# A change to a kernel

A Trainium2 kernel in raw Bass. Each change is traced through the code before it is run; then its result is given, and at the end why.

## The inputs

From the reference program:

~~~python
D_MODEL = 2048
BATCH = 1
SEQ = 256
DEPTH = 2
N_A_LAYERS = DEPTH // 2
N_B_LAYERS = DEPTH - N_A_LAYERS
RWKV_HEAD = 64
RWKV_HEADS = D_MODEL // RWKV_HEAD
D_DECAY_LORA = max(32, int(round(1.8 * D_MODEL ** 0.5 / 32)) * 32)
D_AAA_LORA = max(32, int(round(1.8 * D_MODEL ** 0.5 / 32)) * 32)
D_GATE_LORA = max(32, int(round(0.6 * D_MODEL ** 0.8 / 32)) * 32)
GN_EPS = 64e-5
MOBA_HEAD_DIM = 128
MOBA_HEADS = D_MODEL // MOBA_HEAD_DIM
MOBA_BLOCK = 256
MOBA_TOPK = 3
MOBA_Q_CHUNK = 32
NEG = -1e30
D_FF = ((8 * D_MODEL // 3 + 255) // 256) * 256
ALPHA = (2 * DEPTH) ** 0.25
BETA = (8 * DEPTH) ** -0.25
LN_EPS = 1e-5
kernel_name = "yoco_rwkv7_moba_deepnorm"
_drawn_inputs = setup_inputs
def setup_inputs(seed: int = 0) -> dict:
    key = jax.random.key(seed)
    ks = iter(jax.random.split(key, 40))
    f32 = jnp.float32
    D, F, H, N = D_MODEL, D_FF, RWKV_HEADS, RWKV_HEAD
    A, Bn = N_A_LAYERS, N_B_LAYERS
    HD = MOBA_HEADS * MOBA_HEAD_DIM
    def dense(shape, fan_in, scale=1.0):
        return jax.random.normal(next(ks), shape, f32) * (scale * fan_in ** -0.5)
    def noise(shape, s):
        return jax.random.normal(next(ks), shape, f32) * s
    ratio = jnp.arange(D, dtype=f32) / (D - 1)
    w0_base = -6.0 + 5.0 * ratio ** 0.85 + 0.5
    return {
        "x": jax.random.normal(next(ks), (BATCH, SEQ, D), f32),
        "a_mix": jax.random.uniform(next(ks), (A, 6, D), f32, 0.1, 0.9),
        "a_w_r": dense((A, D, D), D),
        "a_w_k": dense((A, D, D), D),
        "a_w_v": dense((A, D, D), D),
        "a_w_o": dense((A, D, D), D, BETA),
        "a_w0": w0_base[None, :] + noise((A, D), 0.1),
        "a_w1": dense((A, D, D_DECAY_LORA), D, 0.1),
        "a_w2": dense((A, D_DECAY_LORA, D), D_DECAY_LORA, 0.1),
        "a_a0": noise((A, D), 0.1),
        "a_a1": dense((A, D, D_AAA_LORA), D, 0.1),
        "a_a2": dense((A, D_AAA_LORA, D), D_AAA_LORA, 0.1),
        "a_g1": dense((A, D, D_GATE_LORA), D),
        "a_g2": dense((A, D_GATE_LORA, D), D_GATE_LORA),
        "a_k_k": 0.85 + noise((A, D), 0.02),
        "a_k_a": 1.0 + noise((A, D), 0.02),
        "a_r_k": -0.04 + noise((A, H, N), 0.02),
        "a_lnx_w": 1.0 + noise((A, D), 0.02),
        "a_lnx_b": noise((A, D), 0.02),
        "kv_w_k": dense((D, HD), D),
        "kv_w_v": dense((D, HD), D),
        "b_w_q": dense((Bn, D, HD), D),
        "b_w_o": dense((Bn, HD, D), HD, BETA),
        "ffn_w_gate": dense((DEPTH, D, F), D),
        "ffn_w_up": dense((DEPTH, D, F), D),
        "ffn_w_down": dense((DEPTH, F, D), F, BETA),
        "ln1_w": 1.0 + noise((DEPTH, D), 0.02),
        "ln1_b": noise((DEPTH, D), 0.02),
        "ln2_w": 1.0 + noise((DEPTH, D), 0.02),
        "ln2_b": noise((DEPTH, D), 0.02),
    }
def setup_inputs(seed=0):
    import zlib
    import numpy as np
    out = dict(_drawn_inputs(seed))
    spreads = {}
    factors = {'a_w1': 8.0,
     'a_w2': 8.0,
     'a_a0': 5.771,
     'a_a1': 8.0,
     'a_a2': 8.0,
     'a_k_k': 8.0,
     'a_k_a': 8.0,
     'a_r_k': 7.811,
     'a_lnx_w': 8.0,
     'a_lnx_b': 8.0}
    for name, (base, spread) in spreads.items():
        noise = np.random.default_rng([zlib.crc32(name.encode()), seed]).standard_normal(out[name].shape)
        drawn = base * np.exp(spread * noise) if base else spread * noise
        out[name] = __import__('jax').numpy.asarray(drawn.astype(out[name].dtype))
    for name, factor in factors.items():
        out[name] = (out[name] * factor).astype(out[name].dtype)
    return out
~~~

## The kernel

This version passes the check below. Parts that the changes do not touch are left out, as marked.

~~~python
from contextlib import ExitStack
import numpy as np
import concourse.bass as bass
from concourse import mybir
F32 = mybir.dt.float32
F32R = mybir.dt.float32r
ALU = mybir.AluOpType
ACT = mybir.ActivationFunctionType
AX = mybir.AxisListType
P = 128
D = 2048
T = 256
TT = T // P
KT = D // P
NB = 512
NJ = D // NB
FF = 5632
FT = FF // P
FB = FF // NB
KC = 2
RING = 4
# ... lines 22 to 25 left out
CJ = KT // KC
# ... lines 27 to 30 left out
CHUNK = 64
# ... lines 32 to 38 left out
FILL = (
    {"inner1": 3, "outer1": 2, "inner2": 2, "state1": 3, "inner3": 2, "outer3": 3, "outer4": 2, "inner5": 3, "outer5": 4},
    SOME,
    {"state1": 1, "inner3": 1, "outer3": 2, "outer4": 2, "inner5": 4, "outer5": 4},
    SOME,
    SOME,
    {"state1": 2, "inner3": 2, "outer3": 3, "outer4": 2, "inner5": 3, "outer5": 4},
# ... lines 46 to 51 stand in the diff
ALPHA = float((2 * DEPTH) ** 0.25)
LN_EPS = 1e-5
GN_EPS = 64e-5
NEG = -1e30
SCALE = float(P) ** -0.5
DECAY = float(np.exp(-0.5))
# ... lines 58 to 60 left out
def constants():
# ... lines 62 to 77 left out
    cap = np.where(t <= s, 3e38, NEG / SCALE)
# ... lines 79 to 82 left out
PH = {}
# ... lines 84 to 87 left out
    PH[_name] = (_c, _j)
# ... lines 89 to 91 left out
class Count:
    def __init__(self, sem):
        self.sem, self.base, self.n = sem, 0, 0
# ... lines 95 to 99 left out
    def enter(self, i, per):
        self.start, self.per = self.n, per
        self.base = i * per + self.start
        self.n = 0
    def leave(self, trips):
        assert self.n == self.per, (self.n, self.per)
        self.base, self.n = 0, self.start + trips * self.per
def trunk(nc, x, rows, rwkv_rows, lora, w, consts, ln_rows, y):
    with ExitStack() as ctx:
        def sem(name):
            return ctx.enter_context(nc.semaphore(name))
        def sb(name, shape, dt=F32, stack=ctx):
            return stack.enter_context(nc.sbuf_tensor(name, shape, dt))
# ... lines 113 to 121 left out
        asm = [sb(f"asm{n}", [P, 3, 2, 2]) for n in range(2)]
# ... lines 123 to 126 left out
        whi = sb("whi", [P, RING, KC, NB], F32R)
        wlo = sb("wlo", [P, RING, KC, NB], F32R)
        with ExitStack() as early:
            a2t = sb("a2t", [P, 8192], stack=early)
        ahi = sb("ahi", [P, KT, T], F32R)
        alo = sb("alo", [P, KT, T], F32R)
        ident = sb("ident", [P, P])
# ... lines 134 to 136 left out
        with ExitStack() as early:
            big = sb("big", [P, 124 * 256], stack=early)
# ... lines 139 to 141 left out
        ps = ctx.enter_context(nc.psum_tensor("ps", [P, 8, NB], F32))
        def carve(base, at, *shape):
            n = int(np.prod(shape))
            v = base[:, at:at + n]
            if len(shape) == 1:
                return v
            names = "abcd"[:len(shape)]
            return v.rearrange(f"p ({' '.join(names)}) -> p {' '.join(names)}", **{q: n for q, n in zip(names[:-1], shape[:-1])})
        KB = 256
        K_ = carve(big, 0, TT, D)
        L_ = carve(big, 16 * KB, TT, D)
# ... lines 153 to 186 left out
        X, Z, XS = tmp("rec2", 2, 4 * CHUNK), tmp("rec2", 2, 4 * CHUNK), tmp("rec2", 4 * CHUNK)
# ... lines 188 to 190 left out
        S = tmp("a2t", 2, 3, CHUNK)
        PC = carve(pad_ring, 0, 3, 2, 4)
        y_sq = carve(big, 32 * KB, TT, 2 * P)
        parb, parw = carve(a2t, 28 * KB, 2, 2 * P), carve(a2t, 30 * KB, 2, 2 * P)
        g2p = [tmp("rec2", 2, 2 * P) for _ in range(3)]
        E = carve(big, 36 * KB, 2, TT, 2 * P)
        BH = (A_, K_)
        rk = carve(big, 32 * KB, NB)
        ntmp = carve(big, 36 * KB, TT, NB)
        rawf = raw[:].rearrange("p s k n -> p s (k n)").rearrange("p s (k n) -> p s k n", k=FK)
        H = carve(common, 0, TT, D)
        Zn = carve(common, 16 * KB, TT, D)
        hF = carve(a2t, KT * T, KT, T)
        gtmp = carve(common, 32 * KB, TT, NB)
        wb = carve(big, 40 * KB, 2, D)
        wb_last = carve(a2t, 0, 2, D)
# ... lines 207 to 213 stand in the diff
        cap = carve(big, 120 * KB, 3 * P)
        raw_landed = [sem(f"raw_landed{s}") for s in range(RING)]
        hi_done, split_done, chunk_used = sem("hi_done"), sem("split_done"), sem("chunk_used")
        bank_free = [sem("bank_free0"), sem("bank_free1")]
        x_in = [sem(f"x_in{b}") for b in range(NJ)]
        rows_in, g1_in, wa1_in, wa2_in, id_in = (sem(n) for n in ("rows_in", "g1_in", "wa1_in", "wa2_in", "id_in"))
        xt_made, xt_copied, xx_done, rows_made = (
            sem(n) for n in ("xt_made", "xt_copied", "xx_done", "rows_made"))
        lmix_done, lora1_made, lora1_copied, ones_set, lora2_made, lora2_copied = (
            sem(n) for n in ("lmix_done", "lora1_made", "lora1_copied", "ones_set", "lora2_made", "lora2_copied"))
        mix_done, mixhi_done, act_ready = sem("mix_done"), sem("mixhi_done"), sem("act_ready")
        dve_step = sem("dve_step")
        masks_in, h0_in, wb_in, cap_in = (sem(n) for n in ("masks_in", "h0_in", "wb_in", "cap_in"))
        cum_made, cum_read, decay_done, nat_done = (sem(n) for n in ("cum_made", "cum_read", "decay_done", "nat_done"))
        ix_set, iz_made, iz_set, ixt_made, ixt_set, first_set, moved = (
            sem(n) for n in ("ix_set", "iz_made", "iz_set", "ixt_made", "ixt_set", "first_set", "moved"))
        y_centred, y_squared = sem("y_centred"), sem("y_squared")
        names = ("tr_made arT_set bkT_set g_made g_set av_made av_set uhw_made uhw_set "
                 "post_made s_made s_set y_made y_set")
        lq = [{n: sem(f"lane{s}_{n}") for n in names.split()} for s in range(2)]
        zz_done, idle_set, y_normed, pool_step = (sem(n) for n in ("zz_done", "idle_set", "y_normed", "pool_step"))
        parb_in, parw_in = ([sem(f"{n}{s}") for s in range(2)] for n in ("parb_in", "parw_in"))
        g2_in = [sem(f"g2_in{s}") for s in range(3)]
        bonus_set, last_z = sem("bonus_set"), sem("last_z")
        npar_in, rk_in, sq_asked, sq_done = (sem(n) for n in ("npar_in", "rk_in", "sq_asked", "sq_done"))
        fill_landed = [sem(f"fill_landed{s}") for s in range(RING)]
        fill_used, fill_copied = sem("fill_used"), sem("fill_copied")
        ix_turned, xt_kept = sem("ix_turned"), sem("xt_kept")
        nk_done = sem("nk_done")
        gate_made, gate_kept = sem("gate_made"), sem("gate_kept")
        z_tr, z_tr_done = sem("z_tr"), sem("z_tr_done")
# ... lines 245 to 252 stand in the diff
        def _(sp):
            def chunk(c, s, src):
                if not isinstance(c, int) or c >= RING:
                    sp.wait_ge(split_done, c - (RING - 1))
                sp.dma_start(raw[:, s], src.rearrange("(k p) n -> p k n", p=P)).then_inc(raw_landed[s], 16)
            def stream(c0, mats, kt, col):
                for n, m in enumerate(mats):
                    for j in range(kt // KC):
                        c = n * (kt // KC) + j
                        chunk(c0 + c, c % RING, m[j * KC * P:(j + 1) * KC * P, col])
            def stream_first(c0, m):
                for ch in range(CJ):
                    if RING <= ch < RING + PLAIN:
                        sp.wait_ge(chunk_used, c0 + ch - RING + 1)
                    chunk(c0 + ch, ch % RING, m[ch * KC * P:(ch + 1) * KC * P, 0:NB])
            def blocks(c0, mats, kt, n, n0=0):
                per = len(mats) * kt // KC
                if per % RING:
                    with sp.Fori(0, n // 2) as i:
                        for b in range(2):
                            for j in range(kt // KC):
                                c = b * (kt // KC) + j
                                chunk(i * (2 * per) + (c0 + c), c % RING,
                                      mats[0][j * KC * P:(j + 1) * KC * P, bass.ds(i * (2 * NB) + (n0 + b) * NB, NB)])
                else:
                    with sp.Fori(0, n) as i:
                        stream(i * per + c0, mats, kt, bass.ds(i * NB + n0 * NB, NB))
# ... lines 280 to 288 left out
            for n in range(LATE * KT // FK):
                if n == RING:
                    sp.wait_ge(chunk_used, PH["wo"][0])
# ... lines 292 to 295 left out
                if n < RING:
                    sp.wait_ge(split_done, PH["wo"][0] - RING + n + 1)
# ... lines 298 to 303 left out
            blocks(PH["wo"][0], [w["o"]], KT, NJ)
            stream_first(PH["up0"][0], w["gate"][0])
            stream(PH["up0"][0] + CJ, [w["up"][0]], KT, slice(0, NB))
            blocks(PH["up0"][0] + 2 * CJ, [w["gate"][0], w["up"][0]], KT, FB - 1, 1)
            blocks(PH["down0"][0], [w["down"][0]], FT, NJ)
            stream_first(PH["kvq"][0], w["kv_k"])
# ... lines 310 to 316 stand in the diff
            blocks(PH["down1"][0], [w["down"][1]], FT, NJ)
            yv = y[0].rearrange("(t p) d -> p t d", p=P)
            for t in range(TT):
                for b in range(NJ):
                    cs = slice(b * NB, (b + 1) * NB)
                    sp.wait_ge(h_done, 3 * TT + t * NJ + b + 1)
# ... lines 323 to 325 left out
        def _(pool):
# ... lines 327 to 329 left out
            def wait_aside(k, ready, value):
                pool.wait_ge(ready, value)
                nc.gpsimd.tensor_tensor(idle[:, k:k + 1], idle[:, 0:1], idle[:, 0:1], ALU.mult)
            nc.gpsimd.dma_start(ident[:], consts[:, C_ID:C_ID + P]).then_inc(id_in, 16)
# ... lines 334 to 342 left out
            for dst, m, bias in ((w2, "w2", "w0"), (a2, "a2", "a0")):
                nc.gpsimd.dma_start(dst[0:LR], lora[m]).then_inc(wa2_in, 16)
                nc.gpsimd.dma_start(dst[LR:LR + 1], lora[bias]).then_inc(wa2_in, 16)
# ... lines 346 to 365 left out
            def then(k, ins):
                pstep.up(ins)
                wait_aside(k, pool_step, pstep.now())
# ... lines 369 to 380 left out
            def bonus(g):
                cs = slice(g * 2 * P, (g + 1) * 2 * P)
                def heads(m):
# ... lines 384 to 398 left out
            pool.wait_ge(chunk_used, PH["wo"][0])
# ... lines 400 to 421 left out
            nc.gpsimd.dma_start(H, xv).then_inc(h0_in, 16)
            lnw = lambda n: ln_rows[n // 2, n % 2].partition_broadcast(P)
            def load_wb(n, ready, value):
                pool.wait_ge(ready, value)
                nc.gpsimd.dma_start(wb, lnw(n)).then_inc(wb_in, 16)
# ... lines 427 to 451 stand in the diff
            return slice(n * CHUNK, (n + 1) * CHUNK)
        @block.tensor
        def _(pe):
            mm, tr = nc.tensor.matmul, nc.tensor.transpose
            def chunk(c, ch, parity, kt, hi, lo):
                s = (ch + (CF * parity if kt == FT else 0)) % RING
                pe.wait_ge(split_done, c + (ch + 1))
                for k2 in range(KC):
                    k = ch * KC + k2
                    for t in range(TT):
                        o, tok = ps[:, 2 * parity + t, :], slice(t * P, (t + 1) * P)
                        mm(o, hi[:, k, tok], whi[:, s, k2, :], start=(k == 0), stop=False)
                        mm(o, hi[:, k, tok], wlo[:, s, k2, :], start=False, stop=False)
                        last = mm(o, lo[:, k, tok], whi[:, s, k2, :], start=False, stop=(k == kt - 1))
                last.then_inc(chunk_used, 1)
            def job(c, u, parity, kt, hi, lo):
                pe.wait_ge(bank_free[parity], u + 1)
                for ch in range(kt // KC):
                    chunk(c, ch, parity, kt, hi, lo)
            def last_job(c, u, kt, hi, lo):
                per = kt // KC
                pe.wait_ge(bank_free[1], u + 1)
                for ch in range(per - RING):
                    chunk(c, ch, 1, kt, hi, lo)
                for t in range(TT):
                    tok = slice(t * P, (t + 1) * P)
                    for ch in range(per - RING, per):
                        s = (ch + (CF if kt == FT else 0)) % RING
                        if t == 0:
                            pe.wait_ge(split_done, c + ch + 1)
# ... lines 482 to 486 left out
                        if t == 1:
                            last.then_inc(chunk_used, 1)
# ... lines 489 to 510 left out
            def jobs(c0, j0, n, kt, hi, lo):
                per = kt // KC
                with pe.Fori(0, n // 2) as i:
                    for b in range(2):
                        job(i * (2 * per) + (c0 + b * per), i + j0 // 2, b, kt, hi, lo)
# ... lines 516 to 530 left out
            for n, (m, buf) in enumerate(((w1, L_), (a1, A_))):
                mx = buf.rearrange("p t (k n) -> p (t k) n", n=T)
# ... lines 533 to 537 left out
            mx = L_.rearrange("p t (k n) -> p (t k) n", n=T)
# ... lines 539 to 555 left out
            def at(g, a, h):
# ... lines 557 to 673 left out
            def state(g, c, aside=None):
# ... lines 675 to 680 left out
                for a in (1, 0):
# ... lines 682 to 691 left out
                    at = P if c == 1 else P + CHUNK
# ... lines 693 to 808 left out
            def normed_job(n, name):
# ... lines 810 to 818 left out
                def plain(t, ch):
                    tok = slice(t * P, (t + 1) * P)
# ... lines 821 to 841 left out
            def ffn(layer):
                c0, j0 = PH[f"up{layer}"]
                u0 = layer * FB
                def h_transposes(i):
                    pe.wait_ge(bank_free[1], i + (j0 // 2 + 2 - u0))
# ... lines 847 to 851 left out
                with pe.Fori(0, FB - 1) as i:
                    job(i * (2 * CJ) + (c0 + 2 * CJ), i + (j0 // 2 + 1), 0, KT, ahi, alo)
                    h_transposes(i + u0)
                    job(i * (2 * CJ) + (c0 + 3 * CJ), i + (j0 // 2 + 1), 1, KT, ahi, alo)
# ... lines 856 to 858 left out
                pe.wait_ge(bank_free[0], j // 2 + 1)
                for ch in range(CF):
                    if ch == CF - KC:
                        pe.wait_ge(hlo_done, u0 + FB)
                    chunk(c, ch, 0, FT, hThi, hTlo)
                    if ch == 1:
                        h_transposes(u0 + FB - 1)
                job(c + CF, j // 2, 1, FT, hThi, hTlo)
# ... lines 867 to 907 stand in the diff
            ffn(1)
        @block.scalar
        def _(act):
            A = nc.scalar.activation
            def split_hi(c, u, n):
                for ch in range(n):
                    s = (c + ch if isinstance(c, int) else ch) % RING
                    act.wait_ge(raw_landed[s], ((c + ch) // RING + 1 if isinstance(c, int) else u + ch // RING + 1) * 16)
                    if not isinstance(c, int) or c + ch >= RING:
                        act.wait_ge(chunk_used, c + (ch - RING + 1))
                    nc.scalar.copy(whi[:, s], raw[:, s]).then_inc(hi_done, 1)
            for g in range(KT // KC):
                act.wait_ge(xt_made, g + 1)
                nc.scalar.copy(xT[:, g * KC:(g + 1) * KC, 1:T + 1], ps[:, 4 + g % 4, :].rearrange("p (k t) -> p k t", k=KC)).then_inc(xt_copied, 1)
            act.wait_ge(rows_made, 2)
            nc.scalar.copy(mixT[:], ps[:, 0, 0:6 * KT]).then_inc(bank_free[0], 1)
            nc.scalar.copy(lnT[:], ps[:, 2, 0:P]).then_inc(bank_free[1], 1)
            split_hi(0, 0, RING)
            act.wait_ge(lora1_made, 1)
            A(hw[0:LR], ps[0:LR, 4, 0:T], ACT.Tanh).then_inc(lora1_copied, 1)
            act.wait_ge(lora1_made, 2)
            nc.scalar.copy(ha[0:LR], ps[0:LR, 5, 0:T]).then_inc(lora1_copied, 1)
            act.wait_ge(lora1_made, 3)
            for m in range(2):
                A(hg[:, m], ps[:, 6 + m, 0:T], ACT.Sigmoid).then_inc(lora1_copied, 1)
            for n in range(2 * NJ):
                act.wait_ge(lora2_made, n + 1)
                dst = (L_, A_)[n // NJ][:, :, (n % NJ) * NB:(n % NJ + 1) * NB]
                A(dst, ps[:, 4 + 2 * (n % 2):6 + 2 * (n % 2), :], ACT.Sigmoid).then_inc(lora2_copied, 1)
            def project(c0, n, dst, col=0):
                with act.Fori(0, n // 2) as i:
                    for b in range(2):
                        split_hi(i * (2 * CJ) + (c0 + b * CJ + RING), i * (2 * CJ // RING) + (c0 + b * CJ + RING) // RING, CJ)
                        act.wait_ge(chunk_used, i * (2 * CJ) + (c0 + (b + 1) * CJ))
                        nc.scalar.copy(dst[:, :, bass.ds(i * (2 * NB) + (col + b * NB), NB)], ps[:, 2 * b:2 * b + 2, :]).then_inc(bank_free[b], 1)
# ... lines 943 to 1100 left out
            def quiet_jobs(c0, n, kt):
                per = kt // KC
                with act.Fori(0, n // 2 - 1) as i:
                    split_hi(i * (2 * per) + (c0 + RING), i * (2 * per // RING) + (c0 + RING) // RING, 2 * per)
                c = c0 + (n - 2) * per + RING
                split_hi(c, c // RING, 2 * per - RING)
            def norm_affine(n, c0):
                def affine(t):
                    for b in range(NJ):
                        act.wait_ge(ln_tr, (n * TT + t) * NJ + b + 1)
                        for k2 in range(4):
                            k = 4 * b + k2
                            ins = A(hF[:, k, t * P:(t + 1) * P], ps[:, 4 + b, k2 * P:(k2 + 1) * P], ACT.Identity,
                                    scale=lnT[:, (n * 2) * KT + k:(n * 2) * KT + k + 1],
                                    bias=lnT[:, (n * 2 + 1) * KT + k:(n * 2 + 1) * KT + k + 1])
# ... lines 1116 to 1120 left out
                act.wait_ge(chunk_used, c0 + PLAIN - RING + 1)
                nc.scalar.copy(whi[:, PLAIN], raw[:, PLAIN]).then_inc(hi_done, 1)
                affine(1)
            def ffn(layer):
                c0, _ = PH[f"up{layer}"]
                u0 = layer * FB
                def hidden_hi(i, f0):
                    act.wait_ge(h_tr, i + 1)
                    A(hThi[:, f0, :], ps[:, 4:6, :].rearrange("p a (k t) -> p (a k) t", k=2), ACT.Copy).then_inc(hhi_done, 1)
                split_hi(c0 + RING, c0 // RING + 1, CJ)
                act.wait_ge(chunk_used, c0 + CJ)
                A(gtmp, ps[:, 0:2, :], ACT.Silu).then_inc(bank_free[0], 1)
                split_hi(c0 + RING + CJ, c0 // RING + 1 + CJ // RING, CJ)
                act.wait_ge(h_done, (1 if layer == 0 else 3) * TT)
                with act.Fori(0, FB - 1) as i:
# ... lines 1136 to 1139 left out
                    act.wait_ge(chunk_used, c + CJ)
                    A(gtmp, ps[:, 0:2, :], ACT.Silu).then_inc(bank_free[0], 1)
# ... lines 1142 to 1144 left out
                split_hi(c, c // RING, 1)
                hidden_hi(u0 + FB - 1, slice((FB - 1) * 4, FB * 4))
                split_hi(c + 1, c // RING, NJ * CF - RING - 1)
            norm_affine(0, PH["up0"][0])
            ffn(0)
            norm_affine(1, PH["kvq"][0])
            c = PH["kvq"][0]
            for b in range(2):
                split_hi(c + RING + b * CJ, (c + RING + b * CJ) // RING, CJ)
                if b == 0:
                    act.wait_ge(h_done, 2 * TT)
                act.wait_ge(chunk_used, c + (b + 1) * CJ)
# ... lines 1157 to 1182 stand in the diff
        def _(dve):
            V = nc.vector
            step = Count(dve_step)
            def then(ins):
                step.up(ins)
                dve.wait_ge(dve_step, step.now())
# ... lines 1189 to 1200 left out
            def split_lo(c, n, s0=0):
                for ch in range(n):
                    s = (s0 + ch) % RING
                    dve.wait_ge(hi_done, c + (ch + 1))
                    V.tensor_tensor(wlo[:, s], raw[:, s], whi[:, s].bitcast(F32), ALU.subtract).then_inc(split_done, 1)
# ... lines 1206 to 1208 left out
            for g in range(KT // KC):
                dve.wait_ge(xt_copied, g + 1)
                k = slice(g * KC, (g + 1) * KC)
                V.tensor_tensor(xxT[:, k], xT[:, k, 0:T], xT[:, k, 1:T + 1], ALU.subtract).then_inc(xx_done, 1)
            dve.wait_ge(xx_done, KT // KC)
            dve.wait_ge(bank_free[0], 1)
# ... lines 1215 to 1217 left out
            for n, (m, buf) in enumerate(((1, L_), (4, A_), (5, L_))):
                mx = buf.rearrange("p t (k n) -> p (t k) n", n=T)
# ... lines 1220 to 1277 left out
            def quiet(c0, n, kt=KT):
                per = kt // KC
                with dve.Fori(0, n // 2) as i:
                    split_lo(i * (2 * per) + (c0 + RING), 2 * per)
# ... lines 1282 to 1350 left out
            def state(g, c):
                at = P if c == 1 else P + CHUNK
# ... lines 1353 to 1357 left out
            def group_norm(i, part):
                cs = slice(i * 2 * P, (i + 1) * 2 * P)
                yv = R_[:, :, cs]
                def heads(v):
# ... lines 1362 to 1437 left out
            def turned_z(g):
                dve.wait_ge(mixhi_done, 3 * (KT // KC) + g + 1)
                V.tensor_tensor(alo[:, g * KC:(g + 1) * KC], ps[:, 4 + g % 4, :].rearrange("p (k t) -> p k t", k=KC),
                                ahi[:, g * KC:(g + 1) * KC].bitcast(F32), ALU.subtract).then_inc(z_tr_done, 1)
# ... lines 1442 to 1456 left out
            split_lo(c + 4, 1)
            for part in range(3, 6):
                group_norm(GROUPS - 1, part)
            dve.wait_ge(y_normed, GROUPS)
            finish(GROUPS - 1)
            for g in range(4, GROUPS):
                turned_z(g)
                if g < GROUPS - 1:
# ... lines 1465 to 1479 stand in the diff
                    V.scalar_tensor_tensor(out=Zn[:, :, cs], in0=H[:, :, cs], scalar=ALPHA, in1=ps[:, 2 * (b % 2):2 * (b % 2) + 2, :],
                                           op0=ALU.mult, op1=ALU.add).then_inc(bank_free[b % 2], 1)
                    dve.wait_ge(bank_free[b % 2], (c_jobs[n] + b) // 2 + 2)
                    for t in range(TT):
                        V.bn_stats(stats[:, t, b, :], Zn[:, t, cs])
            def last_block(c0, kt, n, t):
                c_next = c0 + NJ * kt // KC
                cs = slice((NJ - 1) * NB, NJ * NB)
                if t == 0:
                    dve.wait_ge(tile_done, n + 1)
                else:
                    dve.wait_ge(chunk_used, c_next)
# ... lines 1492 to 1494 left out
                elif t == 0:
                    ins.then_inc(split_done, 1)
                    dve.wait_ge(split_done, c_next + 1)
                else:
                    ins.then_inc(bank_free[1], 1)
                    dve.wait_ge(bank_free[1], (c_jobs[n] + NJ - 1) // 2 + 2)
# ... lines 1501 to 1505 left out
                if c_next < CHUNKS:
                    ins.then_inc(split_done, 1)
# ... lines 1508 to 1541 left out
            def natural_and_split(n, c0):
                c = c0 + RING + 1
                for t in range(TT):
                    for j in range(2):
                        ahead = 2 if t or j else 1
# ... lines 1547 to 1550 left out
            def ffn(layer):
                c0, j0 = PH[f"up{layer}"]
                u0 = layer * FB
                def multiply(c_end, up_seen):
                    dve.wait_ge(bank_free[0], up_seen)
                    dve.wait_ge(chunk_used, c_end)
                    V.tensor_tensor(gtmp, gtmp, ps[:, 2:4, :], ALU.mult).then_inc(bank_free[1], 1)
                def hidden_lo(i, f0):
                    dve.wait_ge(hhi_done, i + 1)
                    V.tensor_tensor(hTlo[:, f0, :], ps[:, 4:6, :].rearrange("p a (k t) -> p (a k) t", k=2),
                                    hThi[:, f0, :].bitcast(F32), ALU.subtract).then_inc(hlo_done, 1)
                natural_and_split(2 * layer, c0)
                with dve.Fori(0, FB - 1) as i:
                    c = i * (2 * CJ) + (c0 + 2 * CJ)
                    multiply(c, i + (j0 // 2 + 2))
                    split_lo(c + RING, CJ)
                    hidden_lo(i + u0, bass.ds(i * 4, 4))
                    split_lo(c + (RING + CJ), CJ)
                multiply(c0 + FB * 2 * CJ, j0 // 2 + FB + 1)
                split_lo(PH[f"down{layer}"][0] + RING, 1)
                hidden_lo(u0 + FB - 1, slice((FB - 1) * 4, FB * 4))
            residual(PH["wo"][0], KT, 0)
            norm(0, PH["wo"][0], KT, PH["up0"][0])
            ffn(0)
# ... lines 1575 to 1609 stand in the diff
            residual(PH["down1"][0], FT, 3)
            dve.wait_ge(wb_in, 4 * 16)
            for t in range(TT):
                last_block(PH["down1"][0], FT, 3, t)
                for b in range(NJ):
                    cs = slice(b * NB, (b + 1) * NB)
                    V.scalar_tensor_tensor(out=Zn[:, t, cs], in0=Zn[:, t, cs], scalar=mv[:, t, 0:1], in1=wb_last[:, 0, cs],
                                           op0=ALU.subtract, op1=ALU.mult).then_inc(xhat_done, 1)
                for b in range(NJ):
                    cs = slice(b * NB, (b + 1) * NB)
# ... lines 1620 to 1646 left out
~~~

## The check

Each version is built for the chip and then run in the instruction-level simulator with its race detector on. The run must end, and the outputs must be finite and agree with the reference within bounds. A version can fail by a data race, a semaphore race, a deadlock, NaN or inf, wrong values, a read of memory that it has not written, or a refusal by the build. The simulator fills memory that was never written with NaN and refuses most reads of bytes that still belong to an earlier tile. The race detector takes semaphore waits and drains, with what follows from them, as order. Queue order serves between TensorE's matmuls and transposes, except in the row-tile case below; on another engine it does not order a compute instruction's write after an earlier compute instruction's read, whatever the distance. It also counts as data races, when nothing orders them, two engines on one PSUM bank and 32-partition quadrant, reads included; two matmuls from different row tiles of one tiling mode into one bank and quadrant; and two Pool instructions in which different Q7 cores both read or both write the same 16 partitions, the cores being counted from each operand's start partition. A wait on an engine's compute instruction covers its earlier compute instructions. Most reads of SBUF or PSUM bytes last written under another tensor's name are refused, padding included.

## Change 1, to the kernel above

~~~diff
--- before.py
+++ after.py
@@ -46,6 +46,9 @@
     {"inner1": 2, "outer1": 2, "inner2": 2, "state1": 4, "inner3": 2, "outer3": 4, "outer4": 4, "outer5": 4},
     {"inner1": 4, "outer1": 2, "inner2": 2, "state1": 2, "inner3": 2, "outer3": 2, "inner4": 2},
 )
+STEPS = 8
+KEPT = 4
+OUT = [(0, ch) for ch in range(6)] + [(1, ch) for ch in range(6)] + [(0, 6), (0, 7), (1, 6), (1, 7)]
 LEVELS = 6
 HEADS = 16
 DEPTH = 2
@@ -207,7 +210,7 @@
         Kn = carve(big, 40 * KB, TT, D)
         Vn = carve(big, 56 * KB, TT, D)
         Qn = carve(big, 72 * KB, TT, D)
-        stg = [carve(big, (88 + 6 * n) * KB, 3, TT, 2 * P) for n in range(2)]
+        okept = carve(big, 88 * KB, KEPT, 2, T)
         QKT = [carve(big, (100 + 4 * n) * KB, 2, 4 * P) for n in range(2)]
         Sm = [carve(big, (108 + 3 * n) * KB, 2, 3 * P) for n in range(2)]
         PT = [carve(big, (114 + 3 * n) * KB, 2, 3 * P) for n in range(2)]
@@ -245,8 +248,8 @@
         tile_done = sem("tile_done")
         xhat_done, ln_tr, ln_aff, ln_hi, h_done = (sem(n) for n in ("xhat_done", "ln_tr", "ln_aff", "ln_hi", "h_done"))
         h_tr, hhi_done, hlo_done = (sem(n) for n in ("h_tr", "hhi_done", "hlo_done"))
-        anames = "qk_staged v_staged qk_tr qkt_set s_made nm_set p_set p_normed pt_made pt_set o_made ohi_set olo_set"
-        al = [{n: sem(f"heads{s}_{n}") for n in anames.split()} for s in range(2)]
+        qk_tr, qkt_set, s_made, nm_set, p_set, p_normed, pt_made, pt_set, o_made, o_kept, ohi_set, olo_set = (
+            sem(n) for n in ("qk_tr", "qkt_set", "s_made", "nm_set", "p_set", "p_normed", "pt_made", "pt_set", "o_made", "o_kept", "ohi_set", "olo_set"))
         y_out = sem("y_out")
         block = ctx.enter_context(nc.Block())
         @block.sync
@@ -310,7 +313,9 @@
             blocks(PH["kvq"][0] + CJ, [w["kv_k"]], KT, NJ - 1, 1)
             for n, m in enumerate(("kv_v", "q")):
                 blocks(PH["kvq"][0] + (n + 1) * NJ * CJ, [w[m]], KT, NJ)
-            blocks(PH["ao"][0], [w["ao"]], KT, NJ)
+            for e, (b, ch) in enumerate(OUT):
+                chunk(PH["ao"][0] + e, e % RING, w["ao"][ch * KC * P:(ch + 1) * KC * P, b * NB:(b + 1) * NB])
+            blocks(PH["ao"][0] + 2 * CJ, [w["ao"]], KT, NJ - 2, 2)
             stream_first(PH["up1"][0], w["gate"][1])
             stream(PH["up1"][0] + CJ, [w["up"][1]], KT, slice(0, NB))
             blocks(PH["up1"][0] + 2 * CJ, [w["gate"][1], w["up"][1]], KT, FB - 1, 1)
@@ -427,25 +432,7 @@
             load_wb(0, z_tr, KT // KC)
             load_wb(1, chunk_used, PH["kvq"][0])
             nc.gpsimd.dma_start(cap, consts[:, C_CAP:C_END]).then_inc(cap_in, 16)
-            def stage(i, s, which):
-                cs = bass.ds(i * (4 * P) + 2 * s * P, 2 * P)
-                if which == "qk":
-                    nc.gpsimd.tensor_copy(stg[s][:, 0], Qn[:, :, cs])
-                    nc.gpsimd.tensor_copy(stg[s][:, 1], Kn[:, :, cs]).then_inc(al[s]["qk_staged"], 1)
-                else:
-                    nc.gpsimd.tensor_copy(stg[s][:, 2], Vn[:, :, cs]).then_inc(al[s]["v_staged"], 1)
-            q0 = PH["kvq"][1] + 2 * NJ
-            pool.wait_ge(bank_free[0], q0 // 2 + 2)
-            pool.wait_ge(bank_free[1], q0 // 2 + 1)
-            for which in ("qk", "v"):
-                for s in range(2):
-                    stage(0, s, which)
-            with pool.Fori(0, HEADS // 4 - 1) as i:
-                for n, (which, used) in enumerate((("qk", "qk_tr"), ("v", "o_made"))):
-                    for s in range(2):
-                        wait_aside(5 + 2 * n + s, al[s][used], i + 1)
-                        stage(i + 1, s, which)
-            load_wb(2, al[1]["v_staged"], HEADS // 4)
+            load_wb(2, qk_tr, STEPS)
             pool.wait_ge(chunk_used, PH["down1"][0])
             nc.gpsimd.dma_start(wb_last, lnw(3)).then_inc(wb_in, 16)
         def half(n):
@@ -867,41 +854,92 @@
                 last_two(c + 2 * CF, j + 2, FT, hThi, hTlo)
             ffn(0)
             normed_job(1, "kvq")
-            jobs(PH["kvq"][0] + 2 * CJ, PH["kvq"][1] + 2, 10, KT, ahi, alo)
-            for b in range(2):
-                pe.wait_ge(bank_free[b], PH["ao"][1] // 2 + 1)
-            pe.wait_ge(cap_in, 16)
-            with pe.Fori(0, HEADS // 4) as i:
-                one = i + 1
-                lane = [(al[s], 4 * s, stg[s], QKT[s], Sm[s], PT[s]) for s in range(2)]
-                for q, b, st, qkt, sm, pt in lane:
-                    pe.wait_ge(q["qk_staged"], one)
-                    for h in range(2):
-                        for n in range(4):
-                            last = tr(ps[:, b + h, n * P:(n + 1) * P], st[:, n // 2, n % 2, h * P:(h + 1) * P], ident[:])
-                    last.then_inc(q["qk_tr"], 1)
-                for q, b, st, qkt, sm, pt in lane:
-                    pe.wait_ge(q["qkt_set"], one)
-                    for h in range(2):
-                        mm(ps[:, b + 2 + h, 0:P], qkt[:, h, 0:P], qkt[:, h, 2 * P:3 * P], start=True, stop=True)
-                        last = mm(ps[:, b + 2 + h, P:3 * P], qkt[:, h, P:2 * P], qkt[:, h, 2 * P:4 * P], start=True, stop=True)
-                    last.then_inc(q["s_made"], 1)
-                for q, b, st, qkt, sm, pt in lane:
-                    pe.wait_ge(q["p_normed"], one)
-                    for h in range(2):
-                        for n in range(3):
-                            last = tr(ps[:, b + h, n * P:(n + 1) * P], sm[:, h, n * P:(n + 1) * P], ident[:])
-                    last.then_inc(q["pt_made"], 1)
-                for q, b, st, qkt, sm, pt in lane:
-                    pe.wait_ge(q["pt_set"], one)
-                    pe.wait_ge(q["v_staged"], one)
-                    for h in range(2):
-                        v = st[:, 2, :, h * P:(h + 1) * P]
-                        mm(ps[:, b + 2 + h, 0:T], v[:, 0], pt[:, h, 0:2 * P], start=True, stop=False, skip_group_check=True)
-                        last = mm(ps[:, b + 2 + h, P:T], v[:, 1], pt[:, h, 2 * P:3 * P], start=False, stop=True, skip_group_check=True)
-                    last.then_inc(q["o_made"], 1)
-            for q in al:
-                pe.wait_ge(q["olo_set"], HEADS // 4)
+            jobs(PH["kvq"][0] + 2 * CJ, PH["kvq"][1] + 2, 6, KT, ahi, alo)
+            c, j = PH["kvq"][0] + 2 * NJ * CJ, PH["kvq"][1] + 2 * NJ
+            job(c, j // 2, 0, KT, ahi, alo)
+            def heads_tr(i):
+                pe.wait_ge(bank_free[i // 2 % 2], (j + i // 2) // 2 + 2)
+                if i >= 2:
+                    pe.wait_ge(pt_set, i - 1)
+                for h in range(2):
+                    hs = slice((2 * i + h) * P, (2 * i + h + 1) * P)
+                    for n in range(4):
+                        last = tr(ps[:, 4 + h, n * P:(n + 1) * P], (Qn, Kn)[n // 2][:, n % 2, hs], ident[:])
+                last.then_inc(qk_tr, 1)
+            def scores(i):
+                pe.wait_ge(qkt_set, i + 1)
+                if i >= 2:
+                    pe.wait_ge(o_kept if i - 2 < KEPT else olo_set, i - 1)
+                qkt = QKT[i % 2]
+                for h in range(2):
+                    mm(ps[:, 6 + h, 0:P], qkt[:, h, 0:P], qkt[:, h, 2 * P:3 * P], start=True, stop=True)
+                    last = mm(ps[:, 6 + h, P:3 * P], qkt[:, h, P:2 * P], qkt[:, h, 2 * P:4 * P], start=True, stop=True)
+                last.then_inc(s_made, 1)
+            def probs_tr(i):
+                pe.wait_ge(p_normed, i + 1)
+                if i + 1 < STEPS:
+                    pe.wait_ge(qkt_set, i + 2)
+                for h in range(2):
+                    for n in range(3):
+                        last = tr(ps[:, 4 + h, n * P:(n + 1) * P], Sm[i % 2][:, h, n * P:(n + 1) * P], ident[:])
+                last.then_inc(pt_made, 1)
+            def heads_out(i):
+                pe.wait_ge(pt_set, i + 1)
+                if i + 1 < STEPS:
+                    pe.wait_ge(nm_set, i + 2)
+                pt = PT[i % 2]
+                for h in range(2):
+                    hs = slice((2 * i + h) * P, (2 * i + h + 1) * P)
+                    mm(ps[:, 6 + h, 0:T], Vn[:, 0, hs], pt[:, h, 0:2 * P], start=True, stop=False, skip_group_check=True)
+                    last = mm(ps[:, 6 + h, P:T], Vn[:, 1, hs], pt[:, h, 2 * P:3 * P], start=False, stop=True, skip_group_check=True)
+                last.then_inc(o_made, 1)
+            def out_chunk(e):
+                b, ch = OUT[e]
+                if ch == 0:
+                    pe.wait_ge(bank_free[b], PH["ao"][1] // 2 + 1)
+                pe.wait_ge(olo_set, ch + 1)
+                pe.wait_ge(split_done, PH["ao"][0] + e + 1)
+                for k2 in range(KC):
+                    k = ch * KC + k2
+                    for t in range(TT):
+                        o, tok, s = ps[:, 2 * b + t, :], slice(t * P, (t + 1) * P), e % RING
+                        mm(o, ahi[:, k, tok], whi[:, s, k2, :], start=(k == 0), stop=False)
+                        mm(o, ahi[:, k, tok], wlo[:, s, k2, :], start=False, stop=False)
+                        last = mm(o, alo[:, k, tok], whi[:, s, k2, :], start=False, stop=(k == KT - 1))
+                last.then_inc(chunk_used, 1)
+            def linear(p, n):
+                b, ch = p // 2 + 1, p % 2 * 4 + n
+                if ch == 0:
+                    pe.wait_ge(bank_free[b % 2], (j + b) // 2 + 1)
+                chunk(c + b * CJ, ch, b % 2, KT, ahi, alo)
+            for p in range(6):
+                linear(p, 0)
+                heads_tr(p)
+                linear(p, 1)
+                if p:
+                    probs_tr(p - 1)
+                linear(p, 2)
+                scores(p)
+                linear(p, 3)
+                if p:
+                    heads_out(p - 1)
+            for p in range(6, STEPS):
+                out_chunk((p - 6) * 4)
+                heads_tr(p)
+                out_chunk((p - 6) * 4 + 1)
+                probs_tr(p - 1)
+                out_chunk((p - 6) * 4 + 2)
+                scores(p)
+                out_chunk((p - 6) * 4 + 3)
+                heads_out(p - 1)
+            out_chunk(8)
+            out_chunk(9)
+            probs_tr(STEPS - 1)
+            out_chunk(10)
+            heads_out(STEPS - 1)
+            for e in range(11, 2 * CJ):
+                out_chunk(e)
+            c, j = PH["ao"]
             c, j = PH["ao"]
             jobs(c, j, NJ - 2, KT, ahi, alo)
             last_two(c + 2 * CJ, j + 2, KT, ahi, alo)
@@ -1157,26 +1195,59 @@
                 nc.scalar.copy(Kn[:, :, b * NB:(b + 1) * NB], ps[:, 2 * b:2 * b + 2, :]).then_inc(bank_free[b], 1)
             project(c + 2 * CJ, 2, Kn, 2 * NB)
             project(c + NJ * CJ, NJ, Vn)
-            project(c + 2 * NJ * CJ, NJ, Qn)
-            act.wait_ge(bank_free[0], PH["ao"][1] // 2 + 1)
-            act.wait_ge(bank_free[1], PH["ao"][1] // 2 + 1)
-            with act.Fori(0, HEADS // 4) as i:
-                one = i + 1
-                for s, q in enumerate(al):
-                    act.wait_ge(q["nm_set"], one)
-                    for h in range(2):
-                        A(Sm[s][:, h, 0:P], Sm[s][:, h, 0:P], ACT.Exp, bias=asm[s][:, 0, 0, h:h + 1], scale=SCALE,
-                          accum_out=asm[s][:, 1, 0, h:h + 1])
-                        last = A(Sm[s][:, h, P:3 * P], Sm[s][:, h, P:3 * P], ACT.Exp, bias=asm[s][:, 0, 1, h:h + 1], scale=SCALE,
-                                 accum_out=asm[s][:, 1, 1, h:h + 1])
-                    last.then_inc(q["p_set"], 1)
-                for s, q in enumerate(al):
-                    act.wait_ge(q["pt_made"], one)
-                    nc.scalar.copy(PT[s], ps[:, 4 * s:4 * s + 2, 0:3 * P]).then_inc(q["pt_set"], 1)
-                for s, q in enumerate(al):
-                    act.wait_ge(q["o_made"], one)
-                    A(ahi[:, bass.ds(i * 4 + 2 * s, 2), :], ps[:, 4 * s + 2:4 * s + 4, 0:T], ACT.Copy).then_inc(q["ohi_set"], 1)
-            quiet_jobs(PH["ao"][0], NJ, KT)
+            q0 = c + 2 * NJ * CJ
+            def keep_q(b):
+                act.wait_ge(chunk_used, q0 + (b + 1) * CJ)
+                nc.scalar.copy(Qn[:, :, b * NB:(b + 1) * NB], ps[:, 2 * (b % 2):2 * (b % 2) + 2, :]).then_inc(bank_free[b % 2], 1)
+            def probs(i):
+                sm, mx = Sm[i % 2], asm[i % 2]
+                act.wait_ge(nm_set, i + 1)
+                for h in range(2):
+                    A(sm[:, h, 0:P], sm[:, h, 0:P], ACT.Exp, bias=mx[:, 0, 0, h:h + 1], scale=SCALE, accum_out=mx[:, 1, 0, h:h + 1])
+                    last = A(sm[:, h, P:3 * P], sm[:, h, P:3 * P], ACT.Exp, bias=mx[:, 0, 1, h:h + 1], scale=SCALE, accum_out=mx[:, 1, 1, h:h + 1])
+                last.then_inc(p_set, 1)
+            def keep_pt(i):
+                act.wait_ge(pt_made, i + 1)
+                nc.scalar.copy(PT[i % 2], ps[:, 4:6, 0:3 * P]).then_inc(pt_set, 1)
+            def keep_out(i):
+                act.wait_ge(o_made, i + 1)
+                if i < KEPT:
+                    nc.scalar.copy(okept[:, i], ps[:, 6:8, 0:T]).then_inc(o_kept, 1)
+                    return
+                act.wait_ge(chunk_used, min(PH["ao"][0], PH["ao"][0] - CJ + i + 1))
+                nc.scalar.copy(ahi[:, 2 * i:2 * i + 2], ps[:, 6:8, 0:T]).then_inc(ohi_set, 1)
+            def hand_over(i):
+                act.wait_ge(chunk_used, PH["ao"][0] - CJ + i + 1)
+                nc.scalar.copy(ahi[:, 2 * i:2 * i + 2], okept[:, i]).then_inc(ohi_set, 1)
+            split_hi(q0 + RING, 0, CJ)
+            keep_q(0)
+            for p in range(STEPS):
+                ahead = q0 + CJ + 4 * p + RING
+                split_hi(ahead, 0, 1)
+                if p == 5:
+                    hand_over(0)
+                if p == 2 or p == 4 or p == 6:
+                    keep_q(p // 2)
+                split_hi(ahead + 1, 0, 1)
+                if p:
+                    keep_pt(p - 1)
+                if p == 5:
+                    hand_over(1)
+                split_hi(ahead + 2, 0, 1)
+                if p == 5:
+                    hand_over(2)
+                probs(p)
+                split_hi(ahead + 3, 0, 1)
+                if p == 5:
+                    hand_over(3)
+                if p:
+                    keep_out(p - 1)
+            c = PH["ao"][0] + 8 + RING
+            split_hi(c, 0, 2)
+            keep_pt(STEPS - 1)
+            split_hi(c + 2, 0, 1)
+            keep_out(STEPS - 1)
+            split_hi(c + 3, 0, NJ * CJ - 8 - RING - 3)
             norm_affine(2, PH["up1"][0])
             ffn(1)
         @block.vector
@@ -1465,15 +1536,20 @@
                     split_lo(c + g + 1, 1, (g + 1) % RING)
             def residual(c0, kt, n):
                 per = kt // KC
+                done = [c0 + (b + 1) * per for b in range(NJ)]
+                start = {0: RING, 1: 1, 2: 2 * CJ - RING, 3: 1}[n]
+                if n == 2:
+                    done[0] = c0 + 1 + max(e for e, (b, _) in enumerate(OUT) if b == 0)
                 for b in range(NJ):
                     first = c0 + b * per + RING
-                    for ch in range(({KT: RING, FT: 1}[kt] if n in (0, 1, 3) else 0) if b == 0 else 0, per if b < NJ - 1 else per - RING):
+                    for ch in range(max(start - b * per, 0), (done[b] - c0 - b * per) if b < NJ - 1 else per - RING):
                         s = (first + ch) % RING
                         dve.wait_ge(hi_done, first + ch + 1)
                         V.tensor_tensor(wlo[:, s], raw[:, s], whi[:, s].bitcast(F32), ALU.subtract).then_inc(split_done, 1)
                     if b == NJ - 1:
                         break
-                    dve.wait_ge(chunk_used, c0 + (b + 1) * per)
+                    dve.wait_ge(chunk_used, done[b])
+                    start = max(start, done[b] - c0)
                     if b == 0 and n == 0:
                         dve.wait_ge(h0_in, 16)
                     cs = slice(b * NB, (b + 1) * NB)
@@ -1575,35 +1651,60 @@
             residual(PH["down0"][0], FT, 1)
             norm(1, PH["down0"][0], FT, PH["kvq"][0])
             natural_and_split(1, PH["kvq"][0])
-            quiet(PH["kvq"][0] + 2 * CJ, 10)
-            dve.wait_ge(bank_free[0], PH["ao"][1] // 2 + 1)
-            dve.wait_ge(bank_free[1], PH["ao"][1] // 2 + 1)
+            quiet(PH["kvq"][0] + 2 * CJ, 6)
+            q0 = PH["kvq"][0] + 2 * NJ * CJ
+            def ahead(at):
+                split_lo(q0 + at + RING, 1, at % RING)
+            def keep_qkt(i):
+                dve.wait_ge(qk_tr, i + 1)
+                if i >= 2:
+                    dve.wait_ge(s_made, i - 1)
+                V.tensor_copy(QKT[i % 2], ps[:, 4:6, :]).then_inc(qkt_set, 1)
+            def maxima(i):
+                sm, mx = Sm[i % 2], asm[i % 2][:, 0]
+                dve.wait_ge(s_made, i + 1)
+                if i >= 2:
+                    dve.wait_ge(pt_made, i - 1)
+                then(V.tensor_tensor(sm, ps[:, 6:8, 0:3 * P], cap.unsqueeze(1).broadcast_to([P, 2, 3 * P]), ALU.min))
+                V.tensor_reduce(mx[:, 0], sm[:, :, 0:P], AX.X, ALU.max)
+                then(V.tensor_reduce(mx[:, 1], sm[:, :, P:3 * P], AX.X, ALU.max))
+                V.tensor_scalar(mx, mx, NEG / SCALE, -SCALE, ALU.max, ALU.mult).then_inc(nm_set, 1)
+            def norm_probs(i):
+                sm, rs = Sm[i % 2], asm[i % 2][:, 2]
+                dve.wait_ge(p_set, i + 1)
+                then(V.reciprocal(rs, asm[i % 2][:, 1]))
+                V.tensor_tensor(sm[:, :, 0:P], sm[:, :, 0:P], rs[:, 0].unsqueeze(2).broadcast_to([P, 2, P]), ALU.mult)
+                V.tensor_tensor(sm[:, :, P:3 * P], sm[:, :, P:3 * P], rs[:, 1].unsqueeze(2).broadcast_to([P, 2, 2 * P]),
+                                ALU.mult).then_inc(p_normed, 1)
+            def out_lo(i):
+                dve.wait_ge(ohi_set, i + 1)
+                V.tensor_tensor(alo[:, 2 * i:2 * i + 2], okept[:, i] if i < KEPT else ps[:, 6:8, 0:T],
+                                ahi[:, 2 * i:2 * i + 2].bitcast(F32), ALU.subtract).then_inc(olo_set, 1)
+            split_lo(q0 + RING, CJ)
             dve.wait_ge(cap_in, 16)
-            with dve.Fori(0, HEADS // 4) as i:
-                step.enter(i, 2 * 3)
-                one = i + 1
-                for s, q in enumerate(al):
-                    dve.wait_ge(q["qk_tr"], one)
-                    V.tensor_copy(QKT[s], ps[:, 4 * s:4 * s + 2, :]).then_inc(q["qkt_set"], 1)
-                for s, q in enumerate(al):
-                    sm, mx = Sm[s], asm[s][:, 0]
-                    dve.wait_ge(q["s_made"], one)
-                    then(V.tensor_tensor(sm, ps[:, 4 * s + 2:4 * s + 4, 0:3 * P], cap.unsqueeze(1).broadcast_to([P, 2, 3 * P]), ALU.min))
-                    V.tensor_reduce(mx[:, 0], sm[:, :, 0:P], AX.X, ALU.max)
-                    then(V.tensor_reduce(mx[:, 1], sm[:, :, P:3 * P], AX.X, ALU.max))
-                    V.tensor_scalar(mx, mx, NEG / SCALE, -SCALE, ALU.max, ALU.mult).then_inc(q["nm_set"], 1)
-                for s, q in enumerate(al):
-                    sm, rs = Sm[s], asm[s][:, 2]
-                    dve.wait_ge(q["p_set"], one)
-                    then(V.reciprocal(rs, asm[s][:, 1]))
-                    V.tensor_tensor(sm[:, :, 0:P], sm[:, :, 0:P], rs[:, 0].unsqueeze(2).broadcast_to([P, 2, P]), ALU.mult)
-                    V.tensor_tensor(sm[:, :, P:3 * P], sm[:, :, P:3 * P], rs[:, 1].unsqueeze(2).broadcast_to([P, 2, 2 * P]),
-                                    ALU.mult).then_inc(q["p_normed"], 1)
-                for s, q in enumerate(al):
-                    dve.wait_ge(q["ohi_set"], one)
-                    hs = bass.ds(i * 4 + 2 * s, 2)
-                    V.tensor_tensor(alo[:, hs, :], ps[:, 4 * s + 2:4 * s + 4, 0:T], ahi[:, hs, :].bitcast(F32), ALU.subtract).then_inc(q["olo_set"], 1)
-                step.leave(HEADS // 4)
+            for p in range(STEPS):
+                at = CJ + 4 * p
+                ahead(at)
+                keep_qkt(p)
+                if p == 5:
+                    out_lo(0)
+                ahead(at + 1)
+                if p == 5:
+                    out_lo(1)
+                ahead(at + 2)
+                if p == 5:
+                    out_lo(2)
+                maxima(p)
+                ahead(at + 3)
+                if p == 5:
+                    out_lo(3)
+                norm_probs(p)
+                if p > KEPT:
+                    out_lo(p - 1)
+            for n in range(3):
+                ahead(NJ * CJ + 8 + n)
+            out_lo(STEPS - 1)
+            ahead(NJ * CJ + 11)
             residual(PH["ao"][0], KT, 2)
             norm(2, PH["ao"][0], KT, PH["up1"][0])
             ffn(1)
~~~

### Trace

1. Diff in order.
 - Constants: STEPS=8, KEPT=4, and OUT, an order of 16 (block, chunk) pairs.
 - SBUF `big`: `stg` is removed; `okept` (8 KB at 88 KB) takes part of its place.
 - Semaphores: the two-lane sets become single ones, with `o_kept` new.
 - SP: the first 16 `ao` chunks arrive in OUT order, and the other two blocks follow.
 - Pool: staging is removed; `load_wb(2)` now waits for `qk_tr` 8.
 - PE: 6 pipelined jobs, one plain Q job, eight head steps woven with Q chunks and `out_chunk`, then an added `c, j = PH["ao"]` above the retained lines.
 - ACT: unrolled Q copies, probabilities, `keep_out`, `hand_over`. Banks are 0-3 for Q and ao, 4-7 for heads.
 - DVE: `residual` has new starts and `done[0]`; the attention loop is unrolled with `ahead`.

2. Chunk numbers. Let q0 = kvq+64 and A = PH["ao"][0] = q0+32. SP loads A+e into slot e%4 for e=0..15, then `blocks(... + 2 * CJ, ..., NJ - 2, 2)` loads A+16..A+31. That makes 32 chunks, as before. A+e waits for split_done A+e-3.

3. ACT supply. `split_hi(q0 + RING, 0, CJ)` covers q0+4..q0+11. Step p covers q0+12+4p..q0+15+4p, so p=0 gives 12..15, p=4 gives 28..31 and p=7 gives 40..43. Then c = A+12 = q0+44: two chunks, one chunk, then 32-8-4-3 = 17 more from A+15 to A+31. There is no gap and no duplicate.

4. DVE supply. `quiet(...,6)` ends at q0+3, `split_lo(q0 + RING, CJ)` ends at q0+11, and `ahead` runs q0+12..q0+43, then 44..47 = A+15. `residual` n=2 starts at 12 with first = A+4, hence A+16. `done[0]` = A+1+13 = A+14, so b=0 takes ch 12,13 (A+16, A+17). b=1 takes 6,7 (A+18, A+19), b=2 takes A+20..27 and b=3 takes A+28..31. The starts 4, 1 and 1 for n=0, 1, 3 match the old values. Closed.

5. Does Qn arrive in time, and can the join deadlock? `heads_tr(2)` waits for bank_free[1] from `keep_q(1)`. ACT does that at p=2 after splitting q0+20, which needs chunk_used q0+17, the chunk `linear(2,0)` issued before `heads_tr(2)`. `heads_tr(6)` needs `keep_q(3)`, behind the split of A+4, which needs chunk_used A+1. `out_chunk(0)` precedes it and needs olo_set 1, made by DVE at p=5. That closes.

6. Banks 4,5. `heads_tr(i)` overwrites after pt_set i-1, so `keep_pt(i-2)` has read. The read by `keep_qkt(i-1)` is covered by the qkt_set i wait of `scores(i-1)`. `probs_tr(i)` waits for qkt_set i+2, the reader of `heads_tr(i+1)`. Closed.

7. Banks 6,7. `scores(5)` waits for o_kept 4 (`keep_out(3)`). `scores(6)` waits for olo_set 5, which is `out_lo(4)`, the last reader of heads_out(4). `heads_out(i)` waits for nm_set i+2, after `maxima(i+1)` has read. Closed.

8. Can `hand_over` overwrite ahi under the last Q job? `hand_over(3)` waits for chunk_used q0+28, the end of ch 3 of block 3, which reads k=6,7. `keep_out(4)` waits for q0+29. `out_lo` follows ohi_set, so alo is covered by the same wait. okept is written by `keep_out(0..3)` before `hand_over` on ACT, and both ACT and DVE read it: the DVE read follows ohi_set, after o_kept on the same engine. ACT's own read of okept[3], written at p=4, comes after later waits on PE results. Those include o_kept 4, taken by `scores(5)`, but `hand_over(3)` is issued after `probs(5)`, whose nm_set 6 descends from it. For okept[0..2], chunk_used q0+25..27 and pt_made 5 descend from `scores(4)`, which waited o_kept 3. Closed.

9. Sm, PT and QKT are double buffered. Sm[i%2] is rewritten after pt_made i-1. PT[i%2] is rewritten after `keep_out(i-2)` waited for o_made i-1. QKT is rewritten after s_made i-1. `wb` over Kn waits for qk_tr 8, the last Kn read. Closed.

10. The end of the PE section. After `for e in range(11, 2 * CJ): out_chunk(e)`, PE has issued all of A+0..A+15, covering blocks 0 and 1, and chunk_used reaches A+16. The following lines are
 `c, j = PH["ao"]`
 `jobs(c, j, NJ - 2, KT, ahi, alo)`
 `last_two(c + 2 * CJ, j + 2, KT, ahi, alo)`.
 The `jobs` line is old context and was not removed. Does it repeat blocks 0 and 1? NJ-2 = 2, so Fori runs one trip with job(A, j//2, 0) and job(A+8, j//2, 1), and then `last_two` takes A+16 onward. SP, ACT and DVE supply only 32 chunks, while PE now consumes 48. So blocks 0 and 1 are run twice.

11. Does anything hold the repeated jobs back? The first waits for `bank_free[0], j//2 + 1`, already met by `keep_q(2)` and already used by `out_chunk(0)`. Its chunk ch waits for split_done A+ch+1, also long met. Nothing holds it.
 - PSUM: DVE `residual` b=0 waits for chunk_used A+14 (e=13) and reads `ps[:, 0:2, :]`, then raises bank_free[0] to j//2+2. The repeated job writes banks 0 and 1 with `start=(k == 0)` after e=15 and never waits for that value. DVE's read and PE's write of one bank and quadrant are unordered.
 - SBUF: ACT writes whi[0] with A+16 after chunk_used A+13. The repeated ch 0 reads whi[:, 0] under split_done A+1. No wait orders that read with the write. DVE's write of wlo[0] stands the same way.

12. Could ordering arise by accident? The waits of out_chunk(14) and out_chunk(15) stop at split_done A+16. DVE splits A+16 and A+17 before the residual read, so neither wait covers the read nor the writes to slot 0. The Trainium skill's PSUM page says a TensorE write beside a VectorE read of one bank and quadrant is a collision, so even overlap without damage counts.

13. Later effects: chunk_used runs 16 too high, so ACT and DVE waits pass early, and the sums come from wrong weights. These follow the race. No wait loses its source, so a hang is not first. No build rule is visibly broken.

14. Ranking: the attention pipeline and the supply counts close. The retained `jobs(c, j, NJ - 2, ...)` leaves PE unordered against DVE's read of banks 0,1 and against the ACT and DVE refills of whi/wlo, on every schedule. Wrong values would come behind it. The forecast is a data race.

Verdict before the run: it fails with a data race (chance of passing: 3 in 100).

### Result

The version failed with a data race.

~~~text
PsumBankConflict: PSUM bank conflict (core 0): PE WRITE(ps) and the earlier DVE READ(ps) both use PSUM bank 6, partitions 0-31, and nothing orders them: the earlier instruction is DVE instruction #1329 and engine PE is only synchronized with DVE instructions through #1328.
Prior Instruction I-16818 : DVE TensorTensor wait:S[ohi_set]>=7 out=[dt.float32r@alo_set+3072:[[4096, 128], [1, 512]]] in=[dt.float32@ps_set+3072:[[4096, 128], [512, 2], [1, 256]], dt.float32@ahi_set+3072:[[4096, 128], [1, 512]]] op=AluOpType.subtract  update:S[olo_set]++1
Current Instruction I-9993 :  PE Matmult wait:S[pt_set]>=8 out=[dt.float32@ps_set+3072:[[4096, 128], [1, 256]]] in=[dt.float32@big_set+29952:[[31744, 128], [1, 256]], dt.float32@big_set+16128:[[31744, 128], [1, 128]]] start_tensor_calc=True stop_tensor_calc=False tile_size=(128, 128) tile_position=(0, 0) 
~~~

## Trying a fix

DVE's read waits for `ohi_set` 7: it is `out_lo(6)`, reading bank 6 and signalling `olo_set` 7. PE's write waits for `pt_set` 8: it is `heads_out(7)`. Step 7 closed these banks too early. `scores(i)` protects the output of `heads_out(i-2)`, but no `scores(8)` stands between the last two outputs. With i = 7 the `nm_set` wait is skipped, and `out_chunk(0)` to `out_chunk(10)` ask for at most `olo_set` 6. `keep_pt(7)` follows ACT's read only. The change's unrolled `heads_out` must wait for `olo_set` 7; `scores(7)` is too early, since `heads_out(6)` follows it. Separately, the retained `jobs` call of step 10 reruns blocks 0 and 1, giving PE 48 chunks against 32 supplied. It must go, since `out_chunk` replaces it.

~~~diff
--- before.py
+++ after.py
@@ -888,4 +888,6 @@
                 if i + 1 < STEPS:
                     pe.wait_ge(nm_set, i + 2)
+                else:
+                    pe.wait_ge(olo_set, i)
                 pt = PT[i % 2]
                 for h in range(2):
@@ -941,6 +943,4 @@
                 out_chunk(e)
             c, j = PH["ao"]
-            c, j = PH["ao"]
-            jobs(c, j, NJ - 2, KT, ahi, alo)
             last_two(c + 2 * CJ, j + 2, KT, ahi, alo)
             ffn(1)
~~~

`olo_set` 7 puts both banks' reads before `heads_out(7)`. Its source needs `o_made` 7 and A+11's split, hence `chunk_used` A+8; PE has issued both before this wait, so no cycle appears. Without the repeated jobs, PE uses chunks A to A+31 exactly once, and `last_two` waits for the residual's bank releases, likely as elsewhere. The remaining risk is left-out code around `last_two` and reuse of the `okept` bytes; neither looks broken. Chance of passing: 88 in 100.

The patched version passed the check.

The pass confirms that the two edits together clear the check; the patched version was not run on a chip. Waiting for `olo_set` 7 cures the bank fault and orders only the last `heads_out`, giving up its overlap with `out_lo(6)`. The woven head steps stay. Removing the repeated `jobs` call mends a second fault seen in the code, but no run tested either hunk alone. That PE uses each chunk once rests on the left-out body of `last_two`.

## Why change 1 failed

The rule that decides is the check's own: two engines on one PSUM bank and 32-partition quadrant need an order, reads included. Before the change, DVE's queue gave it. The next `qkt_set` of a lane came after that lane's `olo_set`, and PE waited for it before writing the upper banks again.

A chip could be harmed: the Trainium skill's PSUM page says that a TensorE write overlapping a VectorE read there raises `PSUM_COLLISION`, mostly with wrong data read. If PE ran first, `alo` would be made from another head pair's output. Whether timing makes them meet was not run.

The trace in hindsight. Right outcome, wrong cause: steps 10 to 12 decided it with the repeated `jobs`, while the message names banks that step 7 had closed. Step 7 is false: "`heads_out(i)` waits for nm_set i+2" holds only for i up to 6. Step 14's claim that the attention pipeline closes falls with it; the supply counts of SP, ACT and DVE do close at 32 chunks.

Step 8 is false in "chunk_used q0+25..27 and pt_made 5 descend from `scores(4)`": q0+25..27 are `linear(4, 0)` to `linear(4, 2)`, issued before it. The order holds all the same, through the q0+29 wait of the split at p = 5.

Step 6 is inexact in the same way as step 7: the `qkt_set` wait of `probs_tr(i)` is also skipped at i = 7. Its conclusion holds, because there is no `heads_tr(8)`, `scores(7)` has already waited for `qkt_set` 8, and `heads_out(6)` for `pt_set` 7, after which `keep_pt(6)` has read.

The repeated jobs are a real second fault by the code, and the patched version drops them, but the failing run stopped before showing it.

To carry over. When a rolled pipeline is unrolled with `if i + 1 < STEPS` around a wait, recheck the last trip: list every earlier reader of the memory that the trip rewrites, PSUM banks included, and find what still orders each read before the write.
